# Expert-loop synchronisation of the MoE block pipeline: selector set-up, per-block waits, and the semaphore for stores to the expert output buffer

A Trainium2 kernel in raw Bass, reviewed for correctness before it was run.

## The reference

~~~python
import math
import jax, jax.numpy as jnp
from jax import lax
import numpy as np
D_MODEL = 1024
BATCH = 1
SEQ = 256
DEPTH = 1
DEC_BATCH = 8
DEC_SEQ = 1
PAST_LEN = 256
PAGE_SIZE = 128
H_A = 4
DK_A = 128
DV_A = 128
W_A = H_A * DV_A
HGRN_CHUNK = 64
H_B = 4
DK_B = 64
DV_B = 2 * DK_B
QK_B = H_B * 2 * DK_B
W_B = H_B * DV_B
Q_BLOCK = 128
NEG_INF = -1e30
N_EXPERTS = 32
TOP_K = 4
D_FF = D_MODEL
SWIGLU_LIMIT = 7.0
SWIGLU_ALPHA = 1.702
MOE_BLOCK = 128
EPS = 1e-6
IN_SPLITS = (W_A, 2 * W_A, 3 * W_A, 4 * W_A, 4 * W_A + QK_B, 4 * W_A + 2 * QK_B,
             4 * W_A + 2 * QK_B + W_B, 4 * W_A + 2 * QK_B + W_B + D_MODEL)
D_IN = 4 * W_A + 2 * QK_B + W_B + 2 * D_MODEL
kernel_name = 'hgrn2_diffattn_moe_decoder_step'
def _rmsnorm(x, g):
    xf = x.astype(jnp.float32)
    y = xf * lax.rsqrt(jnp.mean(xf * xf, axis=-1, keepdims=True) + EPS)
    return (y * g.astype(jnp.float32)).astype(x.dtype)
def _modulation(c, w_mod, b_mod):
    m = jax.nn.silu(c) @ w_mod + b_mod
    return jnp.split(m[:, None, :], 6, axis=-1)
def _hgrn2(aq, af, ai, ag, s0, lb, g_norm):
    B, L, _ = aq.shape
    f32 = jnp.float32
    lb = lb.reshape(H_A, DK_A).astype(f32)
    q = aq.reshape(B, L, H_A, DK_A).astype(f32)
    f = lb + (1.0 - lb) * jax.nn.sigmoid(af.reshape(B, L, H_A, DK_A).astype(f32))
    k = 1.0 - f
    v = ai.reshape(B, L, H_A, DV_A).astype(f32)
    C = math.gcd(L, HGRN_CHUNK)
    NC = L // C
    q, k, v = (t.reshape(B, NC, C, H_A, t.shape[-1]) for t in (q, k, v))
    gc = jnp.cumsum(jnp.log(f).reshape(B, NC, C, H_A, DK_A), axis=2)
    q_dec = q * jnp.exp(gc)
    k_dec = k * jnp.exp(-gc)
    causal = jnp.tril(jnp.ones((C, C), dtype=bool))
    a = jnp.where(causal, jnp.einsum('bntha,bnsha->bnhts', q_dec, k_dec), 0.0)
    o_intra = jnp.einsum('bnhts,bnshv->bnthv', a, v)
    g_last = gc[:, :, -1]
    kv = jnp.einsum('bnsha,bnshv->bnhav', k * jnp.exp(g_last[:, :, None] - gc), v)
    def step(S, xs):
        qd, gl, kv_c = xs
        o = jnp.einsum('btha,bhav->bthv', qd, S)
        return jnp.exp(gl)[..., None] * S + kv_c, o
    s_fin, o_inter = lax.scan(step, s0.astype(f32),
                              (jnp.moveaxis(q_dec, 1, 0), jnp.moveaxis(g_last, 1, 0), jnp.moveaxis(kv, 1, 0)))
    o = (o_intra + jnp.moveaxis(o_inter, 0, 1)).reshape(B, L, H_A, DV_A)
    o = _rmsnorm(o, g_norm).reshape(B, L, W_A) * jax.nn.silu(ag.astype(f32))
    return o.astype(aq.dtype), s_fin
def _alibi_slopes():
    return jnp.exp2(-8.0 * jnp.arange(1, H_B + 1, dtype=jnp.float32) / H_B)
def _diff_scores(q, k, v, q_pos, k_pos, lam):
    s = jnp.einsum('bqhmd,bkhmd->bhmqk', q, k).astype(jnp.float32) * (DK_B ** -0.5)
    dist = (q_pos[:, None] - k_pos[None, :]).astype(jnp.float32)
    s = s - _alibi_slopes()[None, :, None, None, None] * dist
    s = jnp.where(dist >= 0, s, NEG_INF)
    p = jax.nn.softmax(s, axis=-1)
    p = p[:, :, 0] - lam * p[:, :, 1]
    return jnp.einsum('bhqk,bkhv->bqhv', p, v.astype(jnp.float32))
def _prompt_diff_attention(q, k, v, lam):
    B, L = q.shape[0], q.shape[1]
    nb = L // Q_BLOCK
    pos = jnp.arange(L, dtype=jnp.int32)
    kk = k.reshape(B, L, H_B, 2, DK_B)
    qb = jnp.moveaxis(q.reshape(B, nb, Q_BLOCK, H_B, 2, DK_B), 1, 0)
    pb = pos.reshape(nb, Q_BLOCK)
    ob = lax.map(lambda a: _diff_scores(a[0], kk, v, a[1], pos, lam), (qb, pb))
    return jnp.moveaxis(ob, 0, 1).reshape(B, L, H_B, DV_B)
def _clamped_swiglu(xb, wgu, bgu, wd, bd):
    gu = xb @ wgu + bgu
    glu, lin = gu[:, :D_FF], gu[:, D_FF:]
    glu = jnp.minimum(glu, SWIGLU_LIMIT)
    lin = jnp.clip(lin, -SWIGLU_LIMIT, SWIGLU_LIMIT)
    return ((lin + 1.0) * glu * jax.nn.sigmoid(SWIGLU_ALPHA * glu)) @ wd + bd
def _moe(h, w_router, b_router, w_gate_up, b_gate_up, w_down, b_down):
    B, L, D = h.shape
    T = B * L
    xt = h.reshape(T, D)
    logits = (xt @ w_router + b_router).astype(jnp.float32)
    top_val, top_idx = lax.top_k(logits, TOP_K)
    gates = jax.nn.softmax(top_val, axis=-1)
    n_assign = T * TOP_K
    e_flat = top_idx.reshape(-1)
    tok_flat = jnp.arange(n_assign, dtype=jnp.int32) // TOP_K
    order = jnp.argsort(e_flat)
    e_sorted = e_flat[order]
    tok_sorted = tok_flat[order]
    gate_sorted = gates.reshape(-1)[order]
    counts = jnp.bincount(e_flat, length=N_EXPERTS)
    padded = (counts + MOE_BLOCK - 1) // MOE_BLOCK * MOE_BLOCK
    pad_end = jnp.cumsum(padded)
    pad_start = pad_end - padded
    start = jnp.cumsum(counts) - counts
    dest = pad_start[e_sorted] + jnp.arange(n_assign, dtype=jnp.int32) - start[e_sorted]
    n_blocks = -(-n_assign // MOE_BLOCK) + N_EXPERTS
    x_buf = jnp.zeros((n_blocks * MOE_BLOCK, D), xt.dtype).at[dest].set(xt[tok_sorted])
    block_expert = jnp.minimum(
        jnp.searchsorted(pad_end, jnp.arange(n_blocks, dtype=pad_end.dtype) * MOE_BLOCK, side='right'),
        N_EXPERTS - 1)
    def expert_block(a):
        xb, e = a
        return _clamped_swiglu(xb, w_gate_up[e], b_gate_up[e], w_down[e], b_down[e])
    y_buf = lax.map(expert_block, (x_buf.reshape(n_blocks, MOE_BLOCK, D), block_expert)).reshape(-1, D)
    y = jax.ops.segment_sum(y_buf[dest] * gate_sorted[:, None].astype(y_buf.dtype), tok_sorted,
                            num_segments=T)
    return y.reshape(B, L, D).astype(h.dtype)
def _trunk_layer(x, c, s_hgrn0, k_cache, v_cache, page_table, l, lb,
                 w_mod, b_mod, g_pre_mix, g_post_mix, g_pre_ffn, g_post_ffn,
                 w_in, g_hgrn, lam_q1, lam_k1, lam_q2, lam_k2, g_subln,
                 w_proj_a, w_proj_b, w_out,
                 w_router, b_router, w_gate_up, b_gate_up, w_down, b_down):
    B, L, _ = x.shape
    sh1, sc1, gt1, sh2, sc2, gt2 = _modulation(c, w_mod, b_mod)
    h = _rmsnorm(x, g_pre_mix) * (1.0 + sc1) + sh1
    aq, af, ai, ag, bq, bk, bv, gate_a, gate_b = jnp.split(h @ w_in, IN_SPLITS, axis=-1)
    o_a, s_new = _hgrn2(aq, af, ai, ag, s_hgrn0, lb, g_hgrn)
    lam_init = 0.8 - 0.6 * math.exp(-0.3 * l)
    lam = (jnp.exp(jnp.sum(lam_q1.astype(jnp.float32) * lam_k1.astype(jnp.float32)))
           - jnp.exp(jnp.sum(lam_q2.astype(jnp.float32) * lam_k2.astype(jnp.float32))) + lam_init)
    q = bq.reshape(B, L, H_B, 2, DK_B)
    k_new = bk.reshape(B, L, H_B, 2 * DK_B)
    v_new = bv.reshape(B, L, H_B, DV_B)
    if k_cache is None:
        o_b = _prompt_diff_attention(q, k_new, v_new, lam)
    else:
        past = page_table.shape[1] * k_cache.shape[1]
        k_past = k_cache[page_table].reshape(B, past, H_B, 2 * DK_B)
        v_past = v_cache[page_table].reshape(B, past, H_B, DV_B)
        k_all = jnp.concatenate([k_past, k_new.astype(k_past.dtype)], axis=1)
        v_all = jnp.concatenate([v_past, v_new.astype(v_past.dtype)], axis=1)
        q_pos = past + jnp.arange(L, dtype=jnp.int32)
        k_pos = jnp.arange(past + L, dtype=jnp.int32)
        o_b = _diff_scores(q, k_all.reshape(B, past + L, H_B, 2, DK_B), v_all, q_pos, k_pos, lam)
    o_b = (_rmsnorm(o_b, g_subln) * (1.0 - lam_init)).reshape(B, L, W_B).astype(h.dtype)
    merged = jax.nn.sigmoid(gate_a) * (o_a @ w_proj_a) + jax.nn.sigmoid(gate_b) * (o_b @ w_proj_b)
    x = x + gt1 * _rmsnorm(merged @ w_out, g_post_mix)
    h2 = _rmsnorm(x, g_pre_ffn) * (1.0 + sc2) + sh2
    x = x + gt2 * _rmsnorm(_moe(h2, w_router, b_router, w_gate_up, b_gate_up, w_down, b_down), g_post_ffn)
    return x, s_new, k_new, v_new
def setup_inputs(seed: int = 0) -> dict:
    key = jax.random.key(seed)
    ks = jax.random.split(key, 32)
    f32 = jnp.float32
    n_pages = PAST_LEN // PAGE_SIZE
    n_used = DEC_BATCH * n_pages
    n_pool = n_used + max(1, n_used // 4)
    def nrm(k, shape, scale):
        return scale * jax.random.normal(k, shape, f32)
    def gain(k, shape):
        return 1.0 + 0.05 * jax.random.normal(k, shape, f32)
    page_table = jax.random.permutation(ks[5], n_pool)[:n_used].reshape(DEC_BATCH, n_pages).astype(jnp.int32)
    return {
        'x_prompt': nrm(ks[0], (BATCH, SEQ, D_MODEL), 1.0),
        'x_sample': nrm(ks[1], (DEC_BATCH, DEC_SEQ, D_MODEL), 1.0),
        'cache_k': nrm(ks[2], (DEPTH, n_pool, PAGE_SIZE, H_B, 2 * DK_B), 1.0),
        'cache_v': nrm(ks[3], (DEPTH, n_pool, PAGE_SIZE, H_B, DV_B), 1.0),
        'state_hgrn': nrm(ks[4], (DEPTH, DEC_BATCH, H_A, DK_A, DV_A), 0.5),
        'page_table': page_table,
        'c_prompt': nrm(ks[6], (BATCH, D_MODEL), 1.0),
        'c_sample': nrm(ks[7], (DEC_BATCH, D_MODEL), 1.0),
        'w_mod': nrm(ks[8], (DEPTH, D_MODEL, 6 * D_MODEL), 0.5 * D_MODEL ** -0.5),
        'b_mod': nrm(ks[9], (DEPTH, 6 * D_MODEL), 0.02),
        'g_pre_mix': gain(ks[10], (DEPTH, D_MODEL)),
        'g_post_mix': gain(ks[11], (DEPTH, D_MODEL)),
        'g_pre_ffn': gain(ks[12], (DEPTH, D_MODEL)),
        'g_post_ffn': gain(ks[13], (DEPTH, D_MODEL)),
        'w_in': nrm(ks[14], (DEPTH, D_MODEL, D_IN), D_MODEL ** -0.5),
        'hgrn_lb': nrm(ks[15], (DEPTH + 1, W_A), 0.1),
        'g_hgrn': gain(ks[16], (DEPTH, H_A, DV_A)),
        'lam_q1': nrm(ks[17], (DEPTH, DK_B), 0.1),
        'lam_k1': nrm(ks[18], (DEPTH, DK_B), 0.1),
        'lam_q2': nrm(ks[19], (DEPTH, DK_B), 0.1),
        'lam_k2': nrm(ks[20], (DEPTH, DK_B), 0.1),
        'g_subln': gain(ks[21], (DEPTH, DV_B)),
        'w_proj_a': nrm(ks[22], (DEPTH, W_A, D_MODEL), W_A ** -0.5),
        'w_proj_b': nrm(ks[23], (DEPTH, W_B, D_MODEL), W_B ** -0.5),
        'w_out': nrm(ks[24], (DEPTH, D_MODEL, D_MODEL), D_MODEL ** -0.5),
        'w_router': nrm(ks[25], (DEPTH, D_MODEL, N_EXPERTS), D_MODEL ** -0.5),
        'b_router': nrm(ks[26], (DEPTH, N_EXPERTS), 0.01),
        'w_gate_up': nrm(ks[27], (DEPTH, N_EXPERTS, D_MODEL, 2 * D_FF), D_MODEL ** -0.5),
        'b_gate_up': nrm(ks[28], (DEPTH, N_EXPERTS, 2 * D_FF), 0.01),
        'w_down': nrm(ks[29], (DEPTH, N_EXPERTS, D_FF, D_MODEL), D_FF ** -0.5),
        'b_down': nrm(ks[30], (DEPTH, N_EXPERTS, D_MODEL), 0.01),
    }
def reference(x_prompt, x_sample, cache_k, cache_v, state_hgrn, page_table, c_prompt, c_sample,
              w_mod, b_mod, g_pre_mix, g_post_mix, g_pre_ffn, g_post_ffn, w_in, hgrn_lb, g_hgrn,
              lam_q1, lam_k1, lam_q2, lam_k2, g_subln, w_proj_a, w_proj_b, w_out,
              w_router, b_router, w_gate_up, b_gate_up, w_down, b_down):
    lb_all = jnp.cumsum(jax.nn.softmax(hgrn_lb.astype(jnp.float32), axis=0), axis=0)
    y_p, y_s = x_prompt, x_sample
    k_p_list, v_p_list, s_p_list, k_s_list, v_s_list, s_s_list = [], [], [], [], [], []
    for l in range(DEPTH):
        wl = (w_mod[l], b_mod[l], g_pre_mix[l], g_post_mix[l], g_pre_ffn[l], g_post_ffn[l],
              w_in[l], g_hgrn[l], lam_q1[l], lam_k1[l], lam_q2[l], lam_k2[l], g_subln[l],
              w_proj_a[l], w_proj_b[l], w_out[l],
              w_router[l], b_router[l], w_gate_up[l], b_gate_up[l], w_down[l], b_down[l])
        s0_p = jnp.zeros((x_prompt.shape[0], H_A, DK_A, DV_A), jnp.float32)
        y_p, s_p, k_p, v_p = _trunk_layer(y_p, c_prompt, s0_p, None, None, None, l, lb_all[l], *wl)
        y_s, s_s, k_s, v_s = _trunk_layer(y_s, c_sample, state_hgrn[l], cache_k[l], cache_v[l], page_table,
                                          l, lb_all[l], *wl)
        k_p_list.append(k_p)
        v_p_list.append(v_p)
        s_p_list.append(s_p)
        k_s_list.append(k_s)
        v_s_list.append(v_s)
        s_s_list.append(s_s)
    return (y_p, y_s, jnp.stack(k_p_list), jnp.stack(v_p_list), jnp.stack(s_p_list),
            jnp.stack(k_s_list), jnp.stack(v_s_list), jnp.stack(s_s_list))
_drawn_inputs = setup_inputs
def setup_inputs(seed=0):
    import zlib
    import numpy as np
    out = dict(_drawn_inputs(seed))
    spreads = {}
    factors = {'g_post_ffn': 3.897,
     'g_hgrn': 2.857,
     'lam_q1': 3.112,
     'lam_k1': 5.121,
     'lam_q2': 5.221,
     'lam_k2': 8.0,
     'b_router': 3.098,
     'b_gate_up': 8.0,
     'b_down': 8.0}
    for name, (base, spread) in spreads.items():
        noise = np.random.default_rng([zlib.crc32(name.encode()), seed]).standard_normal(out[name].shape)
        drawn = base * np.exp(spread * noise) if base else spread * noise
        out[name] = __import__('jax').numpy.asarray(drawn.astype(out[name].dtype))
    for name, factor in factors.items():
        out[name] = (out[name] * factor).astype(out[name].dtype)
    return out
~~~

## The kernel before

This version passed the check below.

Parts that the change does not touch are left out, as marked.

~~~python
from contextlib import ExitStack
import numpy as np
import concourse.bass as bass
from concourse import mybir
F32 = mybir.dt.float32
BF16 = mybir.dt.bfloat16
I32 = mybir.dt.int32
U32 = mybir.dt.uint32
ALU = mybir.AluOpType
ACT = mybir.ActivationFunctionType
AX = mybir.AxisListType.X
P = 128
D = 1024
KC = D // P
TP = 256
NS = 8
T = TP + NS
NCH = 3
H = 4
DV = 128
W = H * DV
CHUNK = 64
NHC = TP // CHUNK
PAGE = 128
NPG = 2
PAST = NPG * PAGE
E = 32
TOPK = 4
M = 64
MAXB = E + T * TOPK // M
LIMIT = 7.0
ALPHA = 1.702
EPS = 1e-6
LAM_INIT = 0.2
NEG = -1e30
SLOT = 2048
D_IN = 5632
CONST_WIDTHS = [("ident", 128), ("ones", 128), ("tri", 128), ("iota_slot", M), ("iota_e", E),
                ("causal", 128), ("bias", H * 384), ("scan", T), ("sbias", PAST + 1), ("pair", 32),
                ("selp", 128), ("sels", NS), ("maps", 2), ("lamc", 2), ("onehot_e", E)]
CONST = {}
# ... lines 42 to 45 left out
NCONST = _at
def constants():
    c = np.zeros((P, NCONST), np.float32)
    def put(name, a):
        at, w = CONST[name]
        c[: a.shape[0], at:at + w] = a
    p = np.arange(P)
    put("ident", np.eye(P))
    put("ones", np.ones((P, P)))
    put("tri", (p[:, None] < p[None, :]).astype(np.float32))
    put("iota_slot", np.tile(np.arange(M), (P, 1)))
    put("iota_e", np.tile(np.arange(E), (P, 1)))
# ... lines 58 to 65 left out
    put("scan", np.tile((np.arange(T) % CHUNK != 0) & (np.arange(T) < TP), (P, 1)))
# ... lines 67 to 75 left out
UNITS = ([("mod", 0, i) for i in range(4)] + [("in", 0), ("in", 1)]
# ... lines 77 to 79 left out
UNIT_AT = {u: n for n, u in enumerate(UNITS)}
NU = len(UNITS)
AUX_ORDER = (["vt", "mt0"] + [f"xt{k}" for k in range(KC)] + ["mt1", "mt2"]
# ... lines 83 to 93 left out
AUX = {n: i for i, n in enumerate(AUX_ORDER)}
PROJ_ORDER = ([f"aq{j}" for j in range(4)] + [f"af{j}" for j in range(4)] + ["va0", "va1", "vas"]
# ... lines 96 to 98 left out
PROJ = {n: i for i, n in enumerate(PROJ_ORDER)}
NPROJ = len(PROJ_ORDER)
def build(nc, a, o):
    ctx = ExitStack()
    with ctx:
        def sb(name, shape, dt=F32):
            return ctx.enter_context(nc.sbuf_tensor(name, shape, dt))
        sems = {}
        def S(name):
            if name not in sems:
                sems[name] = ctx.enter_context(nc.semaphore(name))
            return sems[name]
        ring = sb("ring", [P, 4 * SLOT])
        late = sb("late", [P, 8 * SLOT])
        cst = sb("cst", [P, NCONST])
        x = sb("x", [P, NCH, D])
        wide = sb("wide", [P, NCH * D])
# ... lines 116 to 118 left out
        G = sb("G", [P, 2, D])
# ... lines 120 to 125 left out
        att = sb("att", [P, 2, 384])
        tok = sb("tok", [P, W])
        biases = sb("biases", [96, 3 * D], BF16)
        sel = sb("sel", [96, M], BF16)
        small = sb("small", [P, 640])
        A1 = sb("A1", [P, KC, 9])
# ... lines 132 to 138 left out
        ybuf = nc.dram_tensor("ybuf", (MAXB * M, D), F32, kind="Internal").ap()
        PB = [ctx.enter_context(nc.psum_tensor(f"PB{i}", [P, 512], F32)) for i in range(8)]
        def C(name, rows=P):
            at, w = CONST[name]
            return cst[0:rows, at:at + w]
        ident = C("ident")
        def late_tile(i, n=H * T):
            return late[:, i * H * T:i * H * T + n]
        AQ, FG, LN, GC, KK, KD, ET, OA, OB = (
            late_tile(i).rearrange("p (h t) -> p h t", h=H) for i in range(9))
        base = 9 * H * T
        SA = late[:, base:base + NHC * W].rearrange("p (c h v) -> p c h v", c=NHC, h=H)
        S0 = late[:, base + 2048:base + 4096].rearrange("p (s b v) -> p s b v", s=2, b=NS)
        QT = late[:, base + 4096:base + 4096 + H * T].rearrange("p (h t) -> p h t", h=H)
        at = base + 4096 + H * T
        KT_ = late[:, at:at + H * T].rearrange("p (h t) -> p h t", h=H)
        ET_rows = late_tile(6, 2 * W).rearrange("p (c n) -> p c n", c=2)
# ... lines 156 to 176 left out
        VT = sb("VT", [P, P])
        VC, VG1, VG2, VLB, VGA, VGB, NV = 0, 72, 80, 88, 96, 100, 101
        cT = sb("cT", [P, KC, 32])
        at += H * T
        assert at + 612 <= 8 * SLOT
        ssm = late[:, at:at + 612]
        sS = ssm[:, 0:128].rearrange("p (g r) -> p g r", g=NPG)
        sP = ssm[0:64, 128:128 + PAST + 1]
# ... lines 185 to 190 left out
        sm = {}
        at = 0
        for n, w in (("ssq", 3), ("rs", 3), ("lb", 12), ("omlb", 4), ("lam", 8), ("egl", 16), ("nm", 16),
                     ("l", 16), ("r", 16), ("snm", 1), ("sl", 1), ("sr", 1), ("top", 24), ("idx", 24),
                     ("idf", 24), ("ge", 12), ("gs", 3), ("gr", 3), ("g", 12), ("grel", 12),
                     ("nb", 32), ("incl", 32), ("cmp", 32), ("y2", 6), ("vaT", 32), ("vbT", 32),
                     ("osa", 32), ("osb", 32), ("gsl", 1), ("xs", 64), ("coef", 1), ("one", 1), ("big", 40)):
            sm[n] = (at, w)
            at += w
        assert at <= 640, at
        def sv(n, lo=0, hi=None, rows=P, r0=0):
            s, w = sm[n]
            return small[r0:rows, s + lo:s + (w if hi is None else hi)]
        mo = {}
        at = 0
        for n, w in (("glu", 512), ("lin", 512), ("sig", 512), ("actm", 512), ("xT", 512), ("actT", 512),
                     ("y", 512), ("Pm", NCH * M)):
            mo[n] = gates[:, at:at + w]
            at += w
        assert at <= 2 * KC * T
        eqt = att[:, :, :].rearrange("p m n -> p (m n)")
        vaf = va[:, :, :].rearrange("p c n -> p (c n)")
# ... lines 213 to 232 left out
        def _(sp):
# ... lines 234 to 270 left out
            sp.wait_ge(S("tab_ready"), 1)
            with sp.Fori(1, E) as e:
                before = sp.value_load(used_tab[0:1, bass.ds(e, 1)], min_val=0, max_val=12 * MAXB)
                for u in range(12):
# ... lines 275 to 277 left out
        def _(pool):
            pool.dma_start(pgt[0:1, :], a["page_table"].rearrange("(a b) n -> a (b n)", a=1)).then_inc(S("pg_loaded"), 16)
            for j in range(4):
                b = a["b_mod"]
                src = bass.AP(b.tensor, j * 512, [[0, 32], [2048, 3], [1, 512]])
                pool.dma_start(mod[32 * j:32 * j + 32, :, :], src).then_inc(S("bmod_loaded"), 16)
                g = a["g_post_mix"] if j < 2 else a["g_post_ffn"]
                src = bass.AP(g.tensor, (j % 2) * 512, [[0, 32], [1, 512]])
                pool.dma_start(gpost[32 * j:32 * j + 32, :], src).then_inc(S("gpost_loaded"), 16)
            pool.dma_start(bias_f[:, 0:2 * D], a["b_gate_up"][0]).then_inc(S("bias_loaded"), 16)
            pool.dma_start(bias_f[:, 2 * D:3 * D], a["b_down"][0]).then_inc(S("bias_loaded"), 16)
            for i, n in enumerate(("lam_q1", "lam_k1", "lam_q2", "lam_k2")):
                pool.dma_start(lamv[:, i, :], bass.AP(a[n].tensor, 0, [[0, P], [1, 64]])).then_inc(S("lam_loaded"), 16)
            pool.dma_start(wr[:, :, :], a["w_router"][0].rearrange("(k p) e -> p k e", p=P)).then_inc(S("wr_loaded"), 16)
            pool.dma_start(br[:, :], bass.AP(a["b_router"].tensor, 0, [[0, P], [1, E]])).then_inc(S("wr_loaded"), 16)
            st_in = a["state_hgrn"][0].rearrange("b h k v -> h k b v")
            st_out = o[7][0].rearrange("b h k v -> h k b v")
            for h in range(2):
                pool.dma_start(S0[:, h, :, :], st_in[h]).then_inc(S(f"s0_{h}_loaded"), 16)
            pool.wait_ge(S("pg_loaded"), 16)
            def pages(b, dst, cache, sem):
                for g in range(NPG):
                    page = pool.value_load(pgt[0:1, b * NPG + g:b * NPG + g + 1], min_val=0,
                                           max_val=a["cache_k"].shape[1] - 1)
                    src = a[cache][0, bass.ds(page, 1), :, :, :].rearrange("a p h n -> p (a h n)")
                    pool.dma_start(dst[:, b % 2, g, :], src).then_inc(S(f"{sem}{b % 2}_loaded"), 16)
            pool.wait_ge(S("state_ready"), 1)
            pool.dma_start(o[4][0, 0].rearrange("h k v -> k h v"), SA[:, NHC - 1, :, :]).then_inc(S("st_stored"), 16)
            for h in range(H):
                pool.wait_ge(S("s0_ready"), h + 1)
                pool.dma_start(st_out[h], S0[:, h % 2, :, :]).then_inc(S("st_stored"), 16)
                if h + 2 < H:
                    pool.wait_ge(S("st_stored"), 16 * (h + 2))
                    pool.wait_ge(S("osa_used"), h + 1)
                    pool.dma_start(S0[:, h % 2, :, :], st_in[h + 2]).then_inc(S(f"s0_{h % 2}_loaded"), 16)
            pool.wait_ge(S("vm_done"), H)
            for b in range(NS):
                if b >= 2:
                    pool.wait_ge(S("k_used"), b - 1)
                pages(b, kpg, "cache_k", "k")
            for b in range(NS):
                if b >= 2:
                    pool.wait_ge(S("v_used"), b - 1)
                pages(b, vpg, "cache_v", "v")
            pool.wait_ge(S("tab_ready"), 1)
            at, _w = CONST["onehot_e"]
            with pool.Fori(0, E) as e:
                first = pool.value_load(tab[0:1, bass.ds(e, 1)], min_val=0, max_val=MAXB)
                pool.wait_ge(S("y_done"), first)
                pool.tensor_copy(sel[:, :], cst[0:96, bass.ds(e + at, 1)].to_broadcast([96, M])).then_inc(S("sel_ready"), 1)
            pool.wait_ge(S("y_all_stored"), 1)
            for c in range(NCH):
                n = rows_of[c]
                for k in range(TOPK):
                    i = c * TOPK + k
                    dst = ring[0:n, i * D:(i + 1) * D] if i < 8 else late[0:n, (i - 8) * D:(i - 7) * D]
                    pool.indirect_dma_start(
                        out=dst, out_offset=None, in_=ybuf,
                        in_offset=bass.IndirectOffsetOnAxis(ap=gint[0:n, i:i + 1].bitcast(U32), axis=0),
                    ).then_inc(S(f"rows{i}_loaded"), 16)
        @block.tensor
        def _(pe):
            def begin(name):
                if AUX[name] >= 3:
                    pe.wait_ge(S("aux_free"), AUX[name] - 2)
                return aux(name)
            def full(mm):
                mm.then_inc(S("aux_full"), 1)
            def unit(*key):
                n = UNIT_AT[key]
                pe.wait_ge(S(f"unit{n % 2}_landed"), 16 * (n // 2 + 1))
                return ring_unit(n)
            def tr(out, in_, n=P):
                return pe.transpose(out, in_, ident[0:n, 0:n])
            pe.wait_ge(S("small_loaded"), 16 * 8)
# ... lines 353 to 431 left out
            for c in range(2):
                bank = begin(f"as{c}")
                for h in range(H):
                    mm = pe.matmul(bank[:, h * P:(h + 1) * P], KD[:, h, c * P:(c + 1) * P],
# ... lines 436 to 468 left out
            for h in range(H):
                pe.wait_ge(S("vm_ready"), h + 1)
                for b in range(2):
                    bank = begin(f"ou{h}{b}")
                    full(pe.matmul(bank[:, :], tok[0:NS, h * P:(h + 1) * P], vm[:, 4 * b:4 * b + 4, :],
                                   start=True, stop=True))
                pe.wait_ge(S("s0_ready"), h + 1)
# ... lines 476 to 480 left out
            for c in range(2):
                bank = begin(f"tok{c}")
                for h in range(H):
                    mm = tr(bank[:, h * P:(h + 1) * P], KT_[:, h, c * P:(c + 1) * P])
# ... lines 485 to 518 left out
            for b in range(NS):
                full(pe.matmul(begin(f"qb{b}")[:, :], ident[0:NS, b:b + 1].to_broadcast([NS, P]), qs_rows[0:NS, :],
                               start=True, stop=True))
            bank = begin("ss")
# ... lines 523 to 593 left out
                if c == 0:
                    pe.wait_ge(S("wr_loaded"), 32)
                for k in range(KC):
                    mm = pe.matmul(bank[0:n, 0:E], hT[:, k, c * P:c * P + n], wr[:, k, :],
                                   start=(k == 0), stop=(k == KC - 1))
                full(mm)
            pe.wait_ge(S("mask_ready"), 1)
            bank = begin("pos")
            for c in range(NCH + 1):
                for b in range(min(c, NCH - 1) + 1):
                    mm = pe.matmul(bank[:, c * E:(c + 1) * E], C("tri") if b == c else C("ones"), mask[:, b, :],
                                   start=(b == 0), stop=(b == min(c, NCH - 1)))
            full(mm)
            spread("g2", mod[:, 2, :], 2)
            def gather():
                for k in range(KC):
                    for c in range(NCH):
                        mm = pe.matmul(PB[3][:, k * M:(k + 1) * M], xn[:, c, k * P:(k + 1) * P],
                                       mo["Pm"][:, c * M:(c + 1) * M], start=(c == 0), stop=(c == NCH - 1))
                mm.then_inc(S("gathered"), 1)
            pe.wait_ge(S("P_ready"), 1)
            gather()
            pe.wait_ge(S("tab_ready"), 1)
            with pe.Fori(0, E) as e:
                first = pe.value_load(tab[0:1, bass.ds(e, 1)], min_val=0, max_val=MAXB)
                last = pe.value_load(tab[0:1, bass.ds(e + 1, 1)], min_val=1, max_val=MAXB)
                with pe.Fori(first, last) as b:
                    pe.wait_ge(S("xT_ready"), b + 1)
                    pe.wait_ge(S("gu_free"), b)
                    for k in range(KC):
                        pe.wait_ge(S(f"w{k}_landed"), (e + 1) * 16)
                        for i in range(2):
                            for half in range(2):
                                mm = pe.matmul(PB[i][64 * half:64 * half + 64, :], mo["xT"][:, k * M:(k + 1) * M],
                                               slot(k)[:, i * D + half * 512:i * D + (half + 1) * 512],
                                               start=(k == 0), stop=False)
                        mm.then_inc(S("w_used"), 1)
                    pe.wait_ge(S("sel_ready"), e + 1)
                    for i in range(2):
                        for half in range(2):
                            mm = pe.matmul(PB[i][64 * half:64 * half + 64, :], sel[:, :],
                                           biases[:, i * D + half * 512:i * D + (half + 1) * 512],
                                           start=False, stop=True)
                    mm.then_inc(S("gu_done"), 1)
                    pe.wait_ge(S("P_ready"), b + 2)
                    gather()
                    pe.wait_ge(S("act_ready"), b + 1)
                    pe.wait_ge(S("actT_ready"), b)
                    for q in range(4):
                        mm = tr(PB[4][:, q * P:(q + 1) * P], mo["actm"][:, q * P:(q + 1) * P])
                    mm.then_inc(S("actT_done"), 1)
                    pe.wait_ge(S("actT_ready"), b + 1)
                    pe.wait_ge(S("y_free"), b)
                    for k in range(KC):
                        if k % 2 == 0:
                            pe.wait_ge(S(f"w{8 + k // 2}_landed"), (e + 1) * 16)
                        for half in range(2):
                            mm = pe.matmul(PB[2][64 * half:64 * half + 64, :],
                                           mo["actT"][:, (k % 4) * P + (k // 4) * M:(k % 4) * P + (k // 4) * M + M],
                                           slot(8 + k // 2)[:, (k % 2) * D + half * 512:(k % 2) * D + (half + 1) * 512],
                                           start=(k == 0), stop=False)
                        if k % 2:
                            mm.then_inc(S("w_used"), 1)
                    for half in range(2):
                        mm = pe.matmul(PB[2][64 * half:64 * half + 64, :], sel[:, :],
                                       biases[:, 2 * D + half * 512:2 * D + (half + 1) * 512], start=False, stop=True)
                    mm.then_inc(S("y_done"), 1)
        @block.scalar
        def _(act):
            chain = {}
            def do(ins, sem="act_link"):
                chain[sem] = chain.get(sem, 0) + 1
                ins.then_inc(S(sem), 1)
                act.wait_ge(S(sem), chain[sem])
            for dst, src in ((vrows[VC:VC + 8, :], a["c_prompt"].rearrange("a (k p) -> (a k) p", p=P)),
                             (vrows[VC + 8:VC + 72, :], a["c_sample"].rearrange("a (k p) -> (a k) p", p=P)),
                             (vrows[VG1:VG1 + 8, :], a["g_pre_mix"].rearrange("a (k p) -> (a k) p", p=P)),
                             (vrows[VG2:VG2 + 8, :], a["g_pre_ffn"].rearrange("a (k p) -> (a k) p", p=P)),
                             (vrows[VLB:VLB + 8, :], a["hgrn_lb"].rearrange("a (k p) -> (a k) p", p=P)),
                             (vrows[VGA:VGA + 4, :], a["g_hgrn"][0]),
                             (vrows[VGB:VGB + 1, :], a["g_subln"]),
                             (cst[:, :], a["consts"])):
                act.dma_start(dst, src).then_inc(S("small_loaded"), 16)
            act.dma_start(x[:, 0:2, :], a["x_prompt"][0].rearrange("(c p) d -> p c d", p=P)).then_inc(S("x_loaded"), 16)
            act.dma_start(x[0:NS, 2, :], a["x_sample"][:, 0, :]).then_inc(S("x_loaded"), 16)
            act.wait_ge(S("tok_zero"), 1)
            reps = (MAXB - E) * M // P * 2
            act.dma_start(ybuf[E * M:, :].rearrange("(p r) (h n) -> p (r h) n", p=P, n=W),
                          tok[:, :].unsqueeze(1).to_broadcast([P, reps, W])).then_inc(S("zeros_stored"), 16)
            act.wait_ge(S("x_loaded"), 32)
            act.wait_ge(S("ssq_zero"), 1)
            for c in range(NCH):
                n = rows_of[c]
                do(act.activation(hTf[0:n, 0:D], x[0:n, c, :], ACT.Square,
                                  accum_out=sv("ssq", c, c + 1, n)), "ssq_ready")
            do(act.activation(sv("rs"), sv("ssq"), ACT.Sqrt, scale=1.0 / D, bias=eps[:, :]), "rms_ready")
            act.wait_ge(S("vt_ready"), 1)
            do(act.activation(VTs[:, 0:72], VT[:, 0:72], ACT.Sigmoid), "csig_ready")
            act.wait_ge(S("lbd_ready"), 1)
            do(act.activation(sv("lb", 4, 12), sv("lb", 4, 12), ACT.Exp), "lbe_ready")
            def bank(name):
                i = PROJ[name]
                act.wait_ge(S("proj_full"), i + 1)
                return PB[i % 4]
            for j in range(4):
                do(act.activation(AQ[:, j, :], bank(f"aq{j}")[:, 0:T], ACT.Copy), "proj_free")
            for j in range(4):
                do(act.activation(FG[:, j, :], bank(f"af{j}")[:, 0:T], ACT.Sigmoid), "proj_free")
            do(act.activation(va[:, 0, :], bank("va0")[:, :], ACT.Copy), "proj_free")
            do(act.activation(va[:, 1, :], bank("va1")[:, :], ACT.Copy), "proj_free")
            do(act.activation(sv("vaT"), bank("vas")[:, 0:32], ACT.Copy), "proj_free")
            for j in range(4):
                do(act.activation(OB[:, j, :], bank(f"ag{j}")[:, 0:T], ACT.Sigmoid))
                do(act.activation(agT[:, j, :], bank(f"ag{j}")[:, 0:T], ACT.Copy), "proj_free")
            for j in range(4):
                do(act.activation(QT[:, j, :], bank(f"bq{j}")[:, 0:T], ACT.Copy, scale=0.125), "proj_free")
            act.wait_ge(S("f_ready"), 1)
# ... lines 711 to 730 left out
            for c in range(2):
                act.wait_ge(S("tok_ready"), c + 1)
                act.dma_start(kout[c], tok[:, :]).then_inc(S("tok_stored"), 16)
            act.wait_ge(S("tok_ready"), 3)
            act.dma_start(o[5][0, :, 0].rearrange("b h n -> b (h n)"), tok[0:NS, :]).then_inc(S("tok_stored"), 16)
            act.wait_ge(S("vbs_ready"), 1)
            act.dma_start(o[6][0, :, 0].rearrange("b h n -> b (h n)"), vbs[:, :]).then_inc(S("out_stored"), 16)
# ... lines 738 to 760 left out
                act.wait_ge(S("yo_full"), c + 1)
                for i in range(2):
                    do(act.activation(eqt[0:n, 0:512], PB[2 * (c % 2) + i][0:n, :], ACT.Square,
                                      accum_out=sv("y2", 2 * c + i, 2 * c + i + 1, n)), "y2_ready")
                act.wait_ge(S("y2_summed"), c + 1)
                do(act.activation(sv("rs", c, c + 1, n), sv("rs", c, c + 1, n), ACT.Sqrt, scale=1.0 / D,
                                  bias=eps[0:n, :]), "yrms_ready")
            for c in range(NCH):
                n = rows_of[c]
                act.wait_ge(S("x1_ready"), c + 1)
                do(act.activation(hTf[0:n, 0:D], x[0:n, c, :], ACT.Square,
                                  accum_out=sv("ssq", c, c + 1, n)), "ssq_ready")
            do(act.activation(sv("rs"), sv("ssq"), ACT.Sqrt, scale=1.0 / D, bias=eps[:, :]), "rms_ready")
            for c in range(NCH):
                n = rows_of[c]
                act.wait_ge(S("top_ready"), c + 1)
                do(act.activation(sv("ge", 4 * c, 4 * c + 4, n), sv("top", 8 * c, 8 * c + 4, n), ACT.Exp,
                                  bias=sv("gr", c, c + 1, n), accum_out=sv("gs", c, c + 1, n)), "ge_ready")
            act.wait_ge(S("gathered"), 1)
            act.activation(mo["xT"], PB[3][:, :], ACT.Copy).then_inc(S("xT_ready"), 1)
            act.wait_ge(S("tab_ready"), 1)
            nblocks = act.value_load(tab[0:1, E:E + 1], min_val=1, max_val=MAXB)
            with act.Fori(0, nblocks) as b:
                act.wait_ge(S("glu_ready"), b + 1)
                act.activation(mo["sig"], mo["glu"], ACT.Sigmoid, scale=ALPHA).then_inc(S("sig_ready"), 1)
                act.wait_ge(S("gathered"), b + 2)
                act.activation(mo["xT"], PB[3][:, :], ACT.Copy).then_inc(S("xT_ready"), 1)
                act.wait_ge(S("actT_done"), b + 1)
                act.wait_ge(S("y_done"), b)
                act.activation(mo["actT"], PB[4][:, :], ACT.Copy).then_inc(S("actT_ready"), 1)
                act.wait_ge(S("y_done"), b + 1)
                act.wait_ge(S("y_stored"), b * 32)
                act.activation(mo["y"], PB[2][:, :], ACT.Copy).then_inc(S("y_free"), 1)
                act.wait_ge(S("y_free"), b + 1)
                for half in range(2):
                    act.dma_start(ybuf[bass.ds(b * M, M), half * 512:(half + 1) * 512],
                                  mo["y"][64 * half:64 * half + 64, :]).then_inc(S("y_stored"), 16)
            act.wait_ge(S("y_stored"), nblocks * 32)
            act.nop().then_inc(S("y_all_stored"), 1)
            for c in range(NCH):
                n = rows_of[c]
                act.wait_ge(S("m_ready"), c + 1)
                do(act.activation(hTf[0:n, 0:D], xn[0:n, c, :], ACT.Square, accum_out=sv("ssq", c, c + 1, n)),
                   "ssq_ready")
                do(act.activation(sv("rs", c, c + 1, n), sv("ssq", c, c + 1, n), ACT.Sqrt, scale=1.0 / D,
                                  bias=eps[0:n, :]), "rms_ready")
            for c in range(NCH):
                act.wait_ge(S("final_ready"), c + 1)
                if c < 2:
                    act.dma_start(o[0][0, c * P:(c + 1) * P, :], xn[:, c, :]).then_inc(S("out_stored"), 16)
                else:
                    act.dma_start(o[1][:, 0, :], xn[0:NS, c, :]).then_inc(S("out_stored"), 16)
            act.wait_ge(S("out_stored"), 16 * 5)
            act.wait_ge(S("tok_stored"), 16 * 3)
            act.wait_ge(S("st_stored"), 16 * (H + 1))
        @block.vector
        def _(dve):
            chain = {}
            def do(ins, sem="dve_link"):
                chain[sem] = chain.get(sem, 0) + 1
                ins.then_inc(S(sem), 1)
                dve.wait_ge(S(sem), chain[sem])
            def bank(name):
                dve.wait_ge(S("aux_full"), AUX[name] + 1)
                return aux(name)
            def ts(out, in_, s1, s2, op0, op1=None, sem="dve_link"):
# ... lines 827 to 834 left out
            do(dve.memset(small[:, :], 0.0))
            do(dve.memset(tok[:, :], 0.0), "tok_zero")
            do(dve.memset(eps[:, :], EPS), "ssq_zero")
            do(dve.memset(cT[:, :, :], 0.0))
# ... lines 839 to 870 left out
            def scale_cols(A, b4, kind, gains):
                src = b4.rearrange("p (q j r) -> p j q r", q=4, j=4)[:, 2 * kind:2 * kind + 2, :, 0:9]
                for j in range(2):
                    g = VT[:, gains + 4 * j:gains + 4 * j + 4].unsqueeze(2).to_broadcast([P, 4, 9])
                    stt(A[:, 4 * j:4 * j + 4, :], src[:, j], 1.0, g, ALU.add, ALU.mult)
            def shift_cols(SH, b4, kind):
# ... lines 877 to 926 left out
            for h in range(H):
                last = GC[:, h, CHUNK - 1:TP:CHUNK].unsqueeze(2).to_broadcast([P, NHC, CHUNK])
                tt(LN[:, h, 0:TP].rearrange("p (c t) -> p c t", c=NHC), last,
                   GC[:, h, 0:TP].rearrange("p (c t) -> p c t", c=NHC), ALU.subtract)
# ... lines 931 to 934 left out
            dve.nop().then_inc(S("hg_qk"), 1)
            dve.wait_ge(S("egl_ready"), 1)
            tt(LN[:, :, 0:TP], LN[:, :, 0:TP], KK[:, :, 0:TP], ALU.mult)
            dve.nop().then_inc(S("hg_k2"), 1)
            for c in range(2):
                copy(ET_rows[:, c, :], bank(f"kt{c}")[:, :], "k2_rows")
                free()
            for c in range(2):
                b = bank(f"as{c}")
                for h in range(H):
                    do(dve.copy_predicated(A_rows[:, c, h, :], C("causal").bitcast(U32), b[:, h * P:(h + 1) * P]))
                free()
            for c in range(NHC):
                b = bank(f"kv{c}")
                for h in range(H):
                    kv = b[:, h * P:(h + 1) * P]
                    if c == 0:
                        copy(SA[:, 0, h, :], kv)
                    else:
                        i = h * NHC + c
                        stt(SA[:, c, h, :], SA[:, c - 1, h, :], sv("egl", i, i + 1), kv, ALU.mult, ALU.add)
                free()
            dve.nop().then_inc(S("state_ready"), 1)
            for h in range(H):
                copy(OA[:, h, 0:TP], bank(f"oa{h}")[:, 0:TP])
                free()
            copy(vas[:, :], bank("vas")[0:NS, :])
            free()
            dve.wait_ge(S("zeros_stored"), 16)
            copy(tok[0:NS, :], bank("kks")[0:NS, :])
            free()
            for h in range(H):
                tt(vm, vas[:, h * P:(h + 1) * P].unsqueeze(1).to_broadcast([NS, NS, P]),
                   ident[0:NS, 0:NS].unsqueeze(2).to_broadcast([NS, NS, P]), ALU.mult, "vm_ready")
                dve.wait_ge(S(f"s0_{h % 2}_loaded"), 16 * (h // 2 + 1))
                for b2 in range(2):
                    b = bank(f"ou{h}{b2}")
                    for i in range(4):
                        s = 4 * b2 + i
                        stt(S0[:, h % 2, s, :], S0[:, h % 2, s, :], FG[:, h, TP + s:TP + s + 1],
                            b[:, i * P:(i + 1) * P], ALU.mult, ALU.add)
                    free()
                dve.nop().then_inc(S("s0_ready"), 1)
                dve.nop().then_inc(S("vm_done"), 1)
            dve.wait_ge(S("osa_used"), H)
            copy(OA[:, :, TP:T], PB[4][:, 0:H * NS].rearrange("p (h b) -> p h b", h=H))
            dve.nop().then_inc(S("oab_ready"), 1)
            for c in range(2):
                if c:
                    dve.wait_ge(S("tok_stored"), 16 * c)
                copy(tok[:, :], bank(f"tok{c}")[:, :])
                free()
                dve.nop().then_inc(S("tok_ready"), 1)
            dve.wait_ge(S("tok_stored"), 32)
            copy(tok[0:NS, :], bank("toks")[0:NS, :])
            free()
            dve.nop().then_inc(S("tok_ready"), 1)
# ... lines 992 to 999 left out
            for h in range(H):
                for m in range(2):
                    i = 2 * h + m
                    b = bank(f"sc{h}{m}")
                    at, _w = CONST["bias"]
                    tt(att[:, m, :], b[:, 0:384], cst[:, at + h * 384:at + (h + 1) * 384], ALU.add)
                    free()
                    for q, (lo, hi) in enumerate(((0, P), (P, 3 * P))):
# ... lines 1008 to 1024 left out
            for b in range(NS):
                q = bank(f"qb{b}")
                dve.wait_ge(S(f"k{b % 2}_loaded"), 32 * (b // 2 + 1))
                tt(prod, kpg[:, b % 2, :, :], q[:, :].unsqueeze(1).to_broadcast([P, NPG, W]), ALU.mult)
                free()
                do(dve.tensor_reduce(sS[:, :, 8 * b:8 * b + 8], prod.rearrange("p g (r d) -> p g r d", d=64),
# ... lines 1031 to 1045 left out
            ts(sC, C("pair", 64), sv("sr", rows=64), None, ALU.mult)
            copy(sPb, sP[:, PAST:PAST + 1].to_broadcast([64, P]))
            dve.nop().then_inc(S("pair_ready"), 1)
            copy(sD, bank("pd")[:, 0:96])
# ... lines 1050 to 1109 left out
            for c in range(NCH):
# ... lines 1111 to 1117 left out
                copy(sv("idf", 8 * c, 8 * c + 8, n), sv("idx", 8 * c, 8 * c + 8, n).bitcast(U32))
                tt(onehot[0:n, c, :, :], C("iota_e", n).unsqueeze(1).to_broadcast([n, TOPK, E]),
                   sv("idf", 8 * c, 8 * c + 4, n).unsqueeze(2).to_broadcast([n, TOPK, E]), ALU.is_equal)
                do(dve.tensor_reduce(mask[0:n, c, :], onehot[0:n, c, :, :].rearrange("p k e -> p e k"), AX, ALU.add))
            dve.nop().then_inc(S("mask_ready"), 1)
# ... lines 1123 to 1134 left out
            for c in range(NCH):
                n = rows_of[c]
                stt(lg[:, c, :], sv("cmp"), float(M), b[:, c * E:(c + 1) * E], ALU.mult, ALU.add)
                tt(eqt[:, 0:TOPK * E].rearrange("p (k e) -> p k e", k=TOPK), onehot[:, c, :, :],
                   lg[:, c, :].unsqueeze(1).to_broadcast([P, TOPK, E]), ALU.mult)
                do(dve.tensor_reduce(sv("g", 4 * c, 4 * c + 4, n),
                                     eqt[0:n, 0:TOPK * E].rearrange("p (k e) -> p k e", k=TOPK), AX, ALU.add))
# ... lines 1142 to 1147 left out
                do(dve.reciprocal(sv("gs", c, c + 1, n), sv("gs", c, c + 1, n)))
                ts(sv("ge", 4 * c, 4 * c + 4, n), sv("ge", 4 * c, 4 * c + 4, n), sv("gs", c, c + 1, n), None, ALU.mult)
            spread_rows("g2")
            iota = C("iota_slot").unsqueeze(1).to_broadcast([P, NCH * TOPK, M])
            eq3 = eqt.rearrange("p (g m) -> p g m", m=M)
            g3 = sv("grel").unsqueeze(2).to_broadcast([P, NCH * TOPK, M])
            eq_sum = eqt.rearrange("p (c k m) -> p c m k", c=NCH, k=TOPK)
            P3 = mo["Pm"].rearrange("p (c m) -> p c m", c=NCH)
            do(dve.tensor_tensor(eq3, iota, g3, ALU.is_equal))
            dve.tensor_reduce(P3, eq_sum, AX, ALU.add).then_inc(S("P_ready"), 1)
            dve.wait_ge(S("P_ready"), 1)
            nblocks = dve.value_load(tab[0:1, E:E + 1], min_val=1, max_val=MAXB)
            with dve.Fori(0, nblocks) as b:
                dve.tensor_scalar(sv("grel"), sv("grel"), float(-M), None, ALU.add).then_inc(S("grel_moved"), 1)
                dve.wait_ge(S("grel_moved"), b + 1)
                dve.tensor_tensor(eq3, iota, g3, ALU.is_equal).then_inc(S("eq_ready"), 1)
                dve.wait_ge(S("eq_ready"), b + 1)
                dve.wait_ge(S("gathered"), b + 1)
                dve.tensor_reduce(P3, eq_sum, AX, ALU.add).then_inc(S("P_ready"), 1)
                dve.wait_ge(S("gu_done"), b + 1)
                dve.wait_ge(S("P_ready"), b + 2)
                dve.tensor_scalar(mo["glu"], PB[0][:, :], LIMIT, None, ALU.min).then_inc(S("glu_ready"), 1)
                dve.tensor_scalar(mo["lin"], PB[1][:, :], LIMIT, -LIMIT, ALU.min, ALU.max).then_inc(S("gu_free"), 1)
                dve.wait_ge(S("glu_ready"), b + 1)
                dve.wait_ge(S("gu_free"), b + 1)
                dve.scalar_tensor_tensor(mo["lin"], mo["lin"], 1.0, mo["glu"], ALU.add, ALU.mult).then_inc(S("lg_ready"), 1)
                dve.wait_ge(S("lg_ready"), b + 1)
                dve.wait_ge(S("sig_ready"), b + 1)
                dve.wait_ge(S("actT_done"), b)
                dve.tensor_tensor(mo["actm"], mo["lin"], mo["sig"], ALU.mult).then_inc(S("act_ready"), 1)
            for c in range(NCH):
                n = rows_of[c]
                for k in range(TOPK):
                    i = c * TOPK + k
                    src = ring[0:n, i * D:(i + 1) * D] if i < 8 else late[0:n, (i - 8) * D:(i - 7) * D]
                    dve.wait_ge(S(f"rows{i}_loaded"), 16)
                    gate = sv("ge", i, i + 1, n)
                    if k == 0:
                        ts(xn[0:n, c, :], src, gate, None, ALU.mult)
                    else:
                        stt(xn[0:n, c, :], src, gate, xn[0:n, c, :], ALU.mult, ALU.add)
                dve.nop().then_inc(S("m_ready"), 1)
                dve.wait_ge(S("rms_ready"), 3 + c)
                do(dve.reciprocal(sv("rs", c, c + 1, n), sv("rs", c, c + 1, n)))
                stt(xn[0:n, c, :], xn[0:n, c, :], sv("rs", c, c + 1, n), G[0:n, c // 2, :], ALU.mult, ALU.mult)
                tt(xn[0:n, c, :], xn[0:n, c, :], x[0:n, c, :], ALU.add)
                dve.nop().then_inc(S("final_ready"), 1)
_INS = ["x_prompt", "x_sample", "cache_k", "cache_v", "state_hgrn", "page_table", "c_prompt", "c_sample",
        "w_mod", "b_mod", "g_pre_mix", "g_post_mix", "g_pre_ffn", "g_post_ffn", "w_in", "hgrn_lb", "g_hgrn",
        "lam_q1", "lam_k1", "lam_q2", "lam_k2", "g_subln", "w_proj_a", "w_proj_b", "w_out",
        "w_router", "b_router", "w_gate_up", "b_gate_up", "w_down", "b_down"]
_OUTS = [(1, TP, D), (NS, 1, D), (1, 1, TP, H, DV), (1, 1, TP, H, DV), (1, 1, H, P, DV),
         (1, NS, 1, H, DV), (1, NS, 1, H, DV), (1, NS, H, P, DV)]
def kernel(**inputs):
    import concourse.bacc as bacc
    from concourse.bass_utils import run_bass_kernel_spmd
    nc = bacc.Bacc("TRN2", target_bir_lowering=False, num_devices=1)
# ... lines 1205 to 1207 left out
    for name, v in given.items():
        arrays[f"in_{name}"] = v
        aps[name] = nc.dram_tensor(f"in_{name}", v.shape, mybir.dt.from_np(v.dtype), kind="ExternalInput").ap()
    outs = [nc.dram_tensor(f"out_{i}", s, F32, kind="ExternalOutput").ap() for i, s in enumerate(_OUTS)]
# ... lines 1212 to 1215 left out
~~~

## The change

The change trims the synchronisation of the per-block MoE loop. Waits on the tensor, scalar and vector engines whose condition another wait on the same path already implies are dropped, so each trip issues fewer semaphore instructions. The selector for expert 0 is built before the Pool loop, which then runs from expert 1. The early zero fill of `ybuf` now counts on `y_stored`, so that one semaphore covers every write to that buffer and later thresholds rise by 16.

~~~diff
--- before.py
+++ after.py
@@ -320,9 +320,10 @@
                     pool.wait_ge(S("v_used"), b - 1)
                 pages(b, vpg, "cache_v", "v")
             pool.wait_ge(S("tab_ready"), 1)
             at, _w = CONST["onehot_e"]
-            with pool.Fori(0, E) as e:
+            pool.tensor_copy(sel[:, :], cst[0:96, at:at + 1].to_broadcast([96, M])).then_inc(S("sel_ready"), 1)
+            with pool.Fori(1, E) as e:
                 first = pool.value_load(tab[0:1, bass.ds(e, 1)], min_val=0, max_val=MAXB)
                 pool.wait_ge(S("y_done"), first)
                 pool.tensor_copy(sel[:, :], cst[0:96, bass.ds(e + at, 1)].to_broadcast([96, M])).then_inc(S("sel_ready"), 1)
             pool.wait_ge(S("y_all_stored"), 1)
@@ -618,9 +619,8 @@
                 first = pe.value_load(tab[0:1, bass.ds(e, 1)], min_val=0, max_val=MAXB)
                 last = pe.value_load(tab[0:1, bass.ds(e + 1, 1)], min_val=1, max_val=MAXB)
                 with pe.Fori(first, last) as b:
                     pe.wait_ge(S("xT_ready"), b + 1)
-                    pe.wait_ge(S("gu_free"), b)
                     for k in range(KC):
                         pe.wait_ge(S(f"w{k}_landed"), (e + 1) * 16)
                         for i in range(2):
                             for half in range(2):
@@ -637,14 +637,12 @@
                     mm.then_inc(S("gu_done"), 1)
                     pe.wait_ge(S("P_ready"), b + 2)
                     gather()
                     pe.wait_ge(S("act_ready"), b + 1)
-                    pe.wait_ge(S("actT_ready"), b)
                     for q in range(4):
                         mm = tr(PB[4][:, q * P:(q + 1) * P], mo["actm"][:, q * P:(q + 1) * P])
                     mm.then_inc(S("actT_done"), 1)
                     pe.wait_ge(S("actT_ready"), b + 1)
-                    pe.wait_ge(S("y_free"), b)
                     for k in range(KC):
                         if k % 2 == 0:
                             pe.wait_ge(S(f"w{8 + k // 2}_landed"), (e + 1) * 16)
                         for half in range(2):
@@ -678,9 +676,9 @@
             act.dma_start(x[0:NS, 2, :], a["x_sample"][:, 0, :]).then_inc(S("x_loaded"), 16)
             act.wait_ge(S("tok_zero"), 1)
             reps = (MAXB - E) * M // P * 2
             act.dma_start(ybuf[E * M:, :].rearrange("(p r) (h n) -> p (r h) n", p=P, n=W),
-                          tok[:, :].unsqueeze(1).to_broadcast([P, reps, W])).then_inc(S("zeros_stored"), 16)
+                          tok[:, :].unsqueeze(1).to_broadcast([P, reps, W])).then_inc(S("y_stored"), 16)
             act.wait_ge(S("x_loaded"), 32)
             act.wait_ge(S("ssq_zero"), 1)
             for c in range(NCH):
                 n = rows_of[c]
@@ -785,18 +783,17 @@
                 act.activation(mo["sig"], mo["glu"], ACT.Sigmoid, scale=ALPHA).then_inc(S("sig_ready"), 1)
                 act.wait_ge(S("gathered"), b + 2)
                 act.activation(mo["xT"], PB[3][:, :], ACT.Copy).then_inc(S("xT_ready"), 1)
                 act.wait_ge(S("actT_done"), b + 1)
-                act.wait_ge(S("y_done"), b)
                 act.activation(mo["actT"], PB[4][:, :], ACT.Copy).then_inc(S("actT_ready"), 1)
                 act.wait_ge(S("y_done"), b + 1)
-                act.wait_ge(S("y_stored"), b * 32)
+                act.wait_ge(S("y_stored"), b * 32 + 16)
                 act.activation(mo["y"], PB[2][:, :], ACT.Copy).then_inc(S("y_free"), 1)
                 act.wait_ge(S("y_free"), b + 1)
                 for half in range(2):
                     act.dma_start(ybuf[bass.ds(b * M, M), half * 512:(half + 1) * 512],
                                   mo["y"][64 * half:64 * half + 64, :]).then_inc(S("y_stored"), 16)
-            act.wait_ge(S("y_stored"), nblocks * 32)
+            act.wait_ge(S("y_stored"), nblocks * 32 + 16)
             act.nop().then_inc(S("y_all_stored"), 1)
             for c in range(NCH):
                 n = rows_of[c]
                 act.wait_ge(S("m_ready"), c + 1)
@@ -959,9 +956,9 @@
                 copy(OA[:, h, 0:TP], bank(f"oa{h}")[:, 0:TP])
                 free()
             copy(vas[:, :], bank("vas")[0:NS, :])
             free()
-            dve.wait_ge(S("zeros_stored"), 16)
+            dve.wait_ge(S("y_stored"), 16)
             copy(tok[0:NS, :], bank("kks")[0:NS, :])
             free()
             for h in range(H):
                 tt(vm, vas[:, h * P:(h + 1) * P].unsqueeze(1).to_broadcast([NS, NS, P]),
@@ -1172,9 +1169,8 @@
                 dve.wait_ge(S("gu_free"), b + 1)
                 dve.scalar_tensor_tensor(mo["lin"], mo["lin"], 1.0, mo["glu"], ALU.add, ALU.mult).then_inc(S("lg_ready"), 1)
                 dve.wait_ge(S("lg_ready"), b + 1)
                 dve.wait_ge(S("sig_ready"), b + 1)
-                dve.wait_ge(S("actT_done"), b)
                 dve.tensor_tensor(mo["actm"], mo["lin"], mo["sig"], ALU.mult).then_inc(S("act_ready"), 1)
             for c in range(NCH):
                 n = rows_of[c]
                 for k in range(TOPK):
~~~

## The check

The check is the build for the chip, then a run in the instruction-level simulator with its race detector on. The run must end, and the outputs must be finite and agree with the reference within bounds. The ways it can end:

A. it passes
B. a data race: two accesses to the same memory (SBUF, PSUM or DRAM) that nothing orders, a PSUM bank conflict among them
C. a semaphore race: a wait that different increments can meet, or an increment or clear that is not ordered with a wait and can change what the wait sees
D. deadlock or hang: instructions wait on each other for ever, whether the build finds the cycle, the simulator stops, or the run times out
E. NaN or inf turns up in an output or on the way
F. wrong values: finite, but they differ from the reference by more than the check allows
G. a read of memory that was never written or still holds another tile's data, or an access out of bounds
H. the build refuses the kernel: no space, an operand or instruction that the hardware rules do not allow, or a check of the builder such as low-precision accumulation
I. the chip stops the program with an error

## The review, before the run

Block numbers `b` run globally, because PE uses `Fori(first, last)` from `tab`. In each case below, the dropped wait asked for the completion of block b-1.

**PB[0]/PB[1], PE without `gu_free >= b`.** DVE reads both banks in block b-1. It then waits `glu_ready` and `gu_free` at b itself before the multiply that raises `act_ready` to b. PE waits `act_ready >= b` inside block b-1, before its transposes. The bank reads are therefore finished before block b's first matmul. Safe.

**PB[4], PE without `actT_ready >= b`.** PE already waited for exactly that value in block b-1, before the down matmuls. Safe.

**PB[2], PE without `y_free >= b`.** ACT copies PB[2] in block b-1 and waits `y_free >= b` before its stores. Only then does it enter block b and raise `actT_ready` to b+1, and PE waits for b+1 before the down matmuls. `xT_ready` would not be enough, since it is raised before the `y` copy, but `actT_ready` comes after it. Safe.

**`mo["actT"]`, ACT without `y_done >= b`.** In block b-1 ACT waits `y_done >= (b-1)+1` before copying PB[2]. It is the same semaphore and value, earlier in the same stream. Safe.

**`mo["actm"]`, DVE without `actT_done >= b`.** DVE still waits `sig_ready >= b+1`. ACT issues that sigmoid in block b, after waiting `actT_done >= b` in block b-1. The write-after-write on DVE is also ordered: `gu_done >= b+1` comes from PE after it waited `act_ready >= b`. Safe.

**First trip.** Every removed wait had threshold 0 at b=0, so nothing is lost. An expert boundary changes nothing, because the order of waits in PE does not depend on `e`.

**`sel`.**
- The hoisted copy reads the column that e=0 used, `at`, with the same 96 rows and the same cast. It still follows `tab_ready`.
- The dropped wait was `y_done >= tab[0]`, which is 0 if block numbering starts at zero.
- Increments are 1 + 31 = 32, against PE waits of e+1 up to 32.
- For e=1, Pool waits `y_done >= tab[1]`, so expert 0's readers are done before `sel` is overwritten. `sp.Fori(1, E)` shows that the loop form is accepted.

**`y_stored`, the place that deserves the least trust.** Its increments are 16 from the zero fill and 32 per block.
- DVE's wait for 16 before overwriting `tok` could be met wrongly only if block stores could come first. They cannot. ACT issues them after `tab_ready`, which depends on router work that follows this DVE wait. At b=0, ACT also waits `b * 32 + 16` = 16 before the first store.
- At trip b the total issued is exactly 16 + 32b, so the wait requires every earlier DMA in full. No partial increments from two DMAs can satisfy it early.
- The final wait, `nblocks * 32 + 16`, is the exact total, at most 48·32+16 = 1552. It releases `y_all_stored` for the gathers.
- The zero fill and block stores to rows from `E*M` up are ordered by the b=0 wait.
- Both kinds of DMA are issued from ACT, so the semaphore does not mix issuing engines.

**Leftover users.** Both visible uses of `zeros_stored` are converted. An untouched user in the omitted lines would hang, but no omitted region has an evident need for it: the fill's source `tok` and destination `ybuf` are both handled in shown code.

**Deadlock.** Removing waits cannot add a cycle. The only raised thresholds are matched by the extra 16 from a DMA issued near the start.

**Shapes, numerics, initialisation.** No operand, layout or arithmetic changes. Matmul start flags and the `ybuf` zero fill's pattern are unchanged.

Chances: A 93%, B 2%, C 2%, D 1%, E 0.3%, F 0.7%, G 0.3%, H 0.5%, I 0.2%.

Forecast: A

## The result

The version passed the check.

## Which parts matter

Each of these was run through the same check:

- the change without its part at lines 622 to 641 (from `pe.wait_ge(S("gu_free"), b)`) of the kernel before: passed the check
- the change without its part at lines 682 to 792 (from `tok[:, :].unsqueeze(1).to_broadcast([P, reps, W])).then_inc(S("zeros_s`) of the kernel before: deadlocked ("DeadlockException: Deadlock detected! / simulate(): machine quiescent with 6 timeline(s) still parked — deadlock: /   core 0 I-1405: parked on SemWait { wait: SyncWait { sync_type: semaphore, id: 165, ant_name: Some("vm_ready"), wait_mode: sem_ge_imm, wait_value: Some(1), wait_reg: None }, receive_overhead_ns: 12 }")
- the change without its part at lines 963 to 1176 (from `dve.wait_ge(S("zeros_stored"), 16)`) of the kernel before: deadlocked ("DeadlockException: Deadlock detected! / simulate(): machine quiescent with 6 timeline(s) still parked — deadlock: /   core 0 I-1405: parked on SemWait { wait: SyncWait { sync_type: semaphore, id: 165, ant_name: Some("vm_ready"), wait_mode: sem_ge_imm, wait_value: Some(1), wait_reg: None }, receive_overhead_ns: 12 }")

## Why

The full change passed. The points below are arguments from the printed lines, and the part runs settle the rename of the zero-fill semaphore.

**`zeros_stored` becomes `y_stored`.** The zero fill now ends in `.then_inc(S("y_stored"), 16)`, and DVE waits `dve.wait_ge(S("y_stored"), 16)` before it overwrites `tok`, the fill's source. Two part runs show that both sides must move together.

- Without the ACT part, the fill raises the old name. DVE then waits for a `y_stored` that only later block stores would raise.
- Without the DVE part, DVE waits for a `zeros_stored` that nothing in the shown code raises.

Both runs deadlocked with six timelines parked, and the one instruction printed waits for `vm_ready` at 1. In code order, DVE's semaphore wait comes first and the `tt(vm, ..., "vm_ready")` that raises `vm_ready` follows it. PE's `pe.wait_ge(S("vm_ready"), h + 1)` has that value at h = 0, so PE waits for DVE, which is held at its own earlier wait. The build did not object: `S(name)` creates any name asked for.

**Thresholds.** At trip b, 16 + 32b has been issued, and ACT waits `b * 32 + 16`. The final wait, `nblocks * 32 + 16`, is also the exact total. Keeping `b * 32` would have let trip 1 proceed at 32 of 48, with 16 increments outstanding. `mo["y"]` could then be overwritten while a store still reads it. The same slip in the final wait could release the gathers too early. Neither slip was run. The b = 0 wait also orders the zero fill before the first block store.

**PE waits.**
- `PB[0]` and `PB[1]`: DVE waits `gu_free` and `glu_ready` before raising `act_ready`, and PE waits for `act_ready` in the same block. The next block's first matmul is therefore after both reads.
- `PB[4]`: PE waits `actT_ready` at b + 1 before the down matmuls, so the next block's transposes come after ACT's copy.
- `PB[2]`: ACT waits `act.wait_ge(S("y_free"), b + 1)` and only then enters the next trip, where it raises the `actT_ready` that PE needs. Had that ACT wait been dropped too, nothing shown would wait for the copy's completion before the stores read `mo["y"]`. That was not run.

Leaving out the part at lines 622 to 641 also passed. By the line numbers, that range covers the `gu_free` wait (622) and the `actT_ready` wait at b (641), but not the `y_free` wait (646). Restoring those two waits costs nothing in correctness; that they are unnecessary rests on the full pass and on the chains above.

**ACT and DVE waits.** The dropped `y_done >= b` repeats the preceding trip's `y_done` wait on the same engine. The dropped `actT_done >= b` is implied by `sig_ready >= b + 1`, because ACT issues that sigmoid after its preceding trip's `actT_done` wait.

**`sel`.** One copy before the loop and 31 inside give the 32 increments PE needs. The loop starting at 1 still waits `y_done` before replacing the selector. The dropped wait had threshold `tab[0]`. In the version before, Pool waited for it ahead of the first `sel_ready`, which PE needs before its first `y_done`. A nonzero `tab[0]` would have deadlocked, and that version passed.

**Not settled.** No run isolates the selector hoist or the `y_free` removal. No run isolates the ACT `y_done` or DVE `actT_done` removal either, since each shares a part with the rename. The code that fills `tab` is not printed.

## On a chip

The pass does not show DMA timing on a chip. The Trainium skill's page "DMA: Bandwidth & Descriptors" says that intermediate counts do not tell which bytes have landed and that DMAs sharing a semaphore can fill each other's count. The `y_stored` thresholds equal the full issued total, so by the code these waits should hold there; no chip run is shown.

## The review in hindsight

The forecast of A was right. The deciding step was the count on `y_stored`: "At trip b the total issued is exactly 16 + 32b, so the wait requires every earlier DMA in full." Together with the check that DVE's wait for 16 can be met only by the zero fill, it closed the riskiest part of the change. The review also said that an untouched user of `zeros_stored` "would hang". The run without the DVE part deadlocked in just that way.

For each wait dropped on PE, ACT and DVE the review named the surviving wait and the trip in which it happens. For `PB[2]` it also noted why `xT_ready` would not have been enough.

One point was left conditional: the dropped threshold "is 0 if block numbering starts at zero". The printed code could have closed it. In the version before, Pool waited `y_done >= tab[0]` before the first `sel_ready`, while PE needs `sel_ready` before its first `y_done`. A nonzero `tab[0]` would have stopped that version, which passed.

## What to carry to other kernels

When an increment moves from one semaphore to another, list every wait on both names and move the waits meant for that increment together with it: two runs here deadlocked because only one side had moved. When a semaphore gains an extra contributor, recount each threshold against the total issued at that point, since for DMAs only the full count means the data has landed. Before dropping a wait, name the surviving wait that implies it and the trip in which it is executed.
